# A change to a kernel

A Trainium2 kernel in raw Bass. Each change is traced through the code before it is run; then its result is given, and at the end why.

## The inputs

From the reference program:

~~~python
D_MODEL = 1024
BATCH = 1
SEQ = 256
DEPTH = 2
N_Q_HEADS = 8
N_KV_HEADS = 2
HEAD_DIM = 128
Q_GROUP = N_Q_HEADS // N_KV_HEADS
ATTN_WIDTH = N_Q_HEADS * HEAD_DIM
KV_WIDTH = N_KV_HEADS * HEAD_DIM
ROPE_AXIS_DIM = HEAD_DIM // 2
ROPE_THETA = 10000.0
GRID_W = 64
Q_BLOCK = 128
LRU_WIDTH = D_MODEL
LRU_BLOCKS = 8
LRU_BLOCK_W = LRU_WIDTH // LRU_BLOCKS
CONV_WIDTH = 4
CONV_PAD_LEFT = 2
CONV_PAD_RIGHT = 1
LRU_C = 8.0
N_BRANCHES = 2
IN_WIDTH = ATTN_WIDTH + 2 * KV_WIDTH + 2 * LRU_WIDTH + N_BRANCHES * D_MODEL
D_FF = 2816
N_EXPERTS = 8
TOP_K = 2
EXPERT_FF = 3584
N_DENSE = (DEPTH + 1) // 2
N_MOE = DEPTH // 2
N_MOD = 6
NORM_EPS = 1e-6
MEM_LEN = 256
MLA_HEADS = 6
MLA_NOPE = 64
MLA_ROPE = 32
MLA_V = 64
MLA_Q_RANK = 256
MLA_KV_RANK = 128
DIFF_HEADS = 6
DIFF_HD = 32
MOBA_HEADS = 4
MOBA_HD = 64
MOBA_BLOCK = 256
MOBA_TOPK = 3
MOBA_Q_CHUNK = 32
CROSS_HEADS = 4
CROSS_HD = D_MODEL // CROSS_HEADS
D_FF_2 = 4 * D_MODEL
EPS = 1e-6
NEG = -1e30
C_Q = MLA_Q_RANK
def setup_inputs(seed=0):
    out = dict(first_inputs(seed))
    for name, value in second_inputs(seed + 1).items():
        if name != "x":
            out[name + "_2"] = value
    return out
def setup_inputs(seed=0):
    import zlib
    import numpy as np
    out = dict(_drawn_inputs(seed))
    spreads = {}
    factors = {'q_norm_gain': 7.28,
     'k_norm_gain': 8.0,
     'lru_b_a': 8.0,
     'lru_b_x': 7.102,
     'router_b': 5.774,
     'attn_norm_2': 3.421,
     'mla_q_norm_2': 8.0,
     'mla_kv_norm_2': 8.0,
     'diff_lambda_q1_2': 3.888,
     'diff_lambda_k1_2': 8.0,
     'diff_sub_norm_2': 5.497,
     'cross_norm_2': 8.0,
     'mem_norm_2': 8.0,
     'final_norm_2': 2.878}
    for name, (base, spread) in spreads.items():
        noise = np.random.default_rng([zlib.crc32(name.encode()), seed]).standard_normal(out[name].shape)
        drawn = base * np.exp(spread * noise) if base else spread * noise
        out[name] = __import__('jax').numpy.asarray(drawn.astype(out[name].dtype))
    for name, factor in factors.items():
        out[name] = (out[name] * factor).astype(out[name].dtype)
    return out
~~~

## The kernel

This version passes the check below. Parts that the changes do not touch are left out, as marked.

~~~python
from contextlib import ExitStack
import math
import numpy as np
import concourse.bass as bass
from concourse import mybir
F32 = mybir.dt.float32
F32R = mybir.dt.float32r
I32 = mybir.dt.int32
ACT = mybir.ActivationFunctionType
ALU = mybir.AluOpType
X = mybir.AxisListType.X
P = 128
T = 256
TT = T // P
D = 1024
KD = D // P
L = 2
# ... lines 18 to 24 left out
FF, EXPERTS, EFF = 2816, 8, 3584
FT, EFT = FF // P, EFF // P
TOP_K = 2
EXTRA = TOP_K * T // (P + 1)
TURNS = EXPERTS + EXTRA
# ... lines 30 to 34 left out
FF2 = 4 * D
# ... lines 36 to 45 left out
GROUPS = EFF // 512
# ... lines 47 to 56 left out
V2N = 36 * L
# ... lines 58 to 60 left out
def mlp_steps():
    n = FF2 // P // 2
# ... lines 63 to 93 left out
def buffer_2(n):
    m = n if n < O2_0 else n - O2_0
    return m % 3 if m % 3 < 2 else ("early" if n < O2_0 else "late")
# ... lines 97 to 111 left out
def expert_slots():
    order = []
    for g in range(GROUPS):
# ... lines 115 to 117 left out
    return order + [("down", GROUPS - 1)]
def expert_events():
    events, pieces = [], [(what, g, half) for what, g in expert_slots() for half in range(2)]
    for p, (what, g, half) in enumerate(pieces):
# ... lines 122 to 126 left out
        if (what, g, half) == ("down", GROUPS - 2, 0):
            events.append(("turn", GROUPS - 1))
# ... lines 129 to 131 left out
def head_and_tail():
    events = expert_events()
    cut = events.index(("piece", 3 * 2 * GROUPS - 5, "up", GROUPS - 1, 1)) + 1
# ... lines 135 to 146 left out
class Tiles:
    def __init__(self):
        self.value, self.who, self.nth, self.bank, self.rotation = {}, {}, {}, {}, []
# ... lines 150 to 158 left out
        for l in range(L):
# ... lines 160 to 206 left out
        for l in range(L):
# ... lines 208 to 253 left out
            self.hidden("mlp", (l,), FF2 // P // 2)
# ... lines 255 to 268 left out
    def hidden(self, name, at, n):
        for j in range(n + LAG):
            if j < n:
                self.add((name, *at, j), "act" if name == "mlp" else "dve")
# ... lines 273 to 277 left out
    def experts(self):
# ... lines 279 to 281 left out
        for e in range(TURNS):
# ... lines 283 to 289 left out
        self.expert_part(tail, TURNS - 1)
        for i in range(2 * TT):
            self.add(("last_scatter", i), "dve")
    def expert_part(self, events, e):
        for kind, *at in events:
            if kind == "piece":
                name, g = piece_key(*at[1:])
                self.add((name, e, g), {"moe_gate": "act", "moe_up": "dve"}.get(name, "acc"))
# ... lines 298 to 323 left out
        self.value[key] = len(self.value) + 1
# ... lines 325 to 330 left out
class Stream:
    def __init__(self):
        self.items, self.last_read = [], []
        for l in range(L):
# ... lines 335 to 373 left out
        for e in range(TURNS):
# ... lines 375 to 377 left out
        for l in range(L):
# ... lines 379 to 395 left out
            self.add(("hold", l + L), ("co", l, TT - 1))
            for g in range(FF2 // 512):
                self.add(("w1", l, g), ("mlp", l, 2 * g + 1))
                self.add(("w2", l, g), ("mlp_down", l, 2 * g + 1))
        self.first_half, self.slot, self.ready, self.before = [], [], [], []
        uses, last = [0] * (2 * RING_B), [None] * (2 * RING_B)
        mix_halves = ffn_slots = 0
        second = {(l, mlp): 0 for l in range(L) for mlp in (False, True)}
        for n, key in enumerate(self.items):
# ... lines 405 to 416 left out
            else:
                mlp = key[0] in ("w1", "w2")
                order = SLOTS_2[key[1]][mlp]
                h = 2 * order[second[key[1], mlp] % len(order)]
                second[key[1], mlp] += 1
# ... lines 422 to 454 left out
def program(nc, I, out):
    plan, stream = Tiles(), Stream()
    with ExitStack() as ctx:
        sems = {}
        def sem(name):
            if name not in sems:
                sems[name] = ctx.enter_context(nc.semaphore(name))
            return sems[name]
# ... lines 463 to 490 left out
        vt1 = everything.cut(L, V1N)
        bmT = everything.cut(L, BMN)
        vt2 = everything.cut(V2N)
        modc = everything.cut(L, 4 * KD)
        spc = everything.cut(L, 2 * KD)
# ... lines 496 to 586 left out
        comb = Region(small_at, 22).cut(TT, TURNS)
        place = Region(small_at + 22, 24).cut(TT, TURNS + 1)
# ... lines 589 to 639 left out
        turned_hi = rounded("turned_hi", lru_at + 3 * TT * D, KD, T)
        hi_early_2 = rounded("hi_early_2", lru_at + 2 * TT * D, 2048)
        oT_hi = rounded("oT_hi", cross_at + 7744, KD, T)
        hi_late_2 = rounded("hi_late_2", cross_at + 10240, 2048)
        hidden_split = rounded("hidden_split", cross_at + 8192, 2, 4, 512)
        w_split_ffn = [rounded("w_split_ffn_0", lru_at + SLOT, 2, 2048), rounded("w_split_ffn_1", sg_at, 2, 2048)]
        hT_hi_ffn = rounded("hT_hi_ffn", lru_at + TT * D, KD, T)
        hidden_split_ffn = rounded("hidden_split_ffn", qT_at, 2, 4, T)
        setup2 = Region(pipe_at + 2816, 1280)
        posk_i, posq_i = setup2.cut(T).bitcast(I32), setup2.cut(TT).bitcast(I32)
        gain_row2 = Region(pipe_at + 2048, D).cut(D)
        posk, posq = setup2.cut(T), setup2.cut(TT)
        lams = setup2.cut(L, 4, DIFF_HD)
        ang = setup2.cut(6, TT, ROPE // 2)
        lprod = setup2.cut(2 * L, DIFF_HD)
        def mix_rounded(n):
            if n % HI_MIX < 2:
                return mix_hi[:, n % HI_MIX]
            return (mix_hi_early if n < MIX_AT["sg", 0] else mix_hi_late)[:, :]
        def place_mem(n, of):
            s, half = stream.slot[n], stream.first_half[n] % 2
            return of(s)[:, 2048 * half:2048 * half + 2048]
        def mix_piece(l, n):
            name, c = MIX_ITEMS[n // 2]
            at = stream.at[name, l, c, n % 2]
            cols = lambda v: v.rearrange("p (k n) -> p k n", k=KD // 2)
            return at, cols(place_mem(at, slot_mem)), cols(place_mem(at, rest_mem)), cols(mix_rounded(n))
        def piece_2(l, n):
            name, c, a, z = PIECES_2[n]
            at = stream.at[(name, l, c) if name in ("o2", "cq", "co") else (name, l)]
            width, buf = WIDTH_2.get(name, 512), buffer_2(n)
            hi = {"early": hi_early_2, "late": hi_late_2}[buf] if isinstance(buf, str) else mix_hi[:, buf]
            return at, *(of(stream.slot[at])[:, a * width:z * width] for of in (slot_mem, rest_mem)), \
                hi[:, 0:(z - a) * width]
        def last_in_buffer_2(l, n):
            same = [m for m in range(n) if buffer_2(m) == buffer_2(n)]
            if same:
# ... lines 677 to 683 stand in the diff
        emptied = {"act": sem("act_emptied"), "dve": sem("dve_emptied")}
        acc_emptied = sem("acc_emptied")
        def slot_mem(s):
            return ring_mem[:, s, :] if s < RING_A else late_slots[s - RING_A]
        def rest_mem(s):
            return ring_rest[:, s, :] if s < RING_A else late_rest[:, s - RING_A, :]
        def bank(key):
            return ps[:, 4 + plan.bank[key] % 4, :]
        def acc(t, c):
            return ps[:, 2 * t + c, :]
        def wait_emptied(eng, key):
            eng.wait_ge(emptied[plan.who[key]], plan.nth[key])
        def full(eng, key):
            eng.wait_ge(pe_done, value[key])
            return bank(key)
        def source(key):
            at = stream.at[key]
            mem = slot_mem(stream.slot[at])
            def part(w, a):
                mem, rows = place_mem(at, slot_mem), D // 2 * key[-1]
                return (mem.rearrange("p (k n) -> p k n", k=KD // 2),
                        w[rows:rows + D // 2].rearrange("(k p) n -> p k n", p=P)[:, :, a:a + 512])
            def cols(w, a, b):
                n = b - a
                k = w.shape[0] // P
                return (mem[:, 0:k * n].rearrange("p (k n) -> p k n", k=k),
                        w.rearrange("(k p) n -> p k n", p=P)[:, :, a:b])
            def deep(w, a, b):
                m = (b - a) // P
                return (mem[:, 0:m * D].rearrange("p (m n) -> p m n", m=m),
                        w[a:b].rearrange("(m p) n -> p m n", p=P))
            name, l = key[0], key[1]
            if name == "mod":
                a = key[2] * D + key[3] * 512
                return [part(I["w_mod"][l], a)]
            starts = {"qkv": 0, "xr": ATTN + 2 * KVW, "gx": ATTN + 2 * KVW + D,
# ... lines 720 to 775 left out
        def over_turns(eng, turn, skipped):
            with eng.Fori(1, EXPERTS) as e:
                turn(e)
            with eng.Fori(EXPERTS, TURNS) as e:
# ... lines 780 to 784 left out
        turn_empties = {who: plan.nth[name, 1, 0] - plan.nth[name, 0, 0]
                        for who, name in (("act", "moe_gate"), ("dve", "moe_up"))}
# ... lines 787 to 796 left out
        n_pieces = len(moe_pieces)
        per_slot = 3 * GROUPS // RING_B
# ... lines 799 to 804 left out
        def piece_done(p, e):
            name, g = piece_key(*moe_pieces[p % n_pieces])
# ... lines 807 to 845 left out
        def piece_step(l, n):
            kind, j = steps_mlp[n]
            return value[("mlp" if kind == "in" else "mlp_down", l, j)]
        block = ctx.enter_context(nc.Block())
        @block.sync
        def _(sp):
            for t in range(TT):
                sp.dma_start(x[:, t], I["x"][0, t * P:(t + 1) * P, :]).then_inc(sem(f"x_landed_{t}"), 16)
            def load(n):
                if stream.items[n][0] == "hold":
                    return
                if stream.before[n]:
                    sp.wait_ge(pe_done, max(value[stream.last_read[b]] for b in stream.before[n]))
                for dst, src in source(stream.items[n]):
                    sp.dma_start(dst, src).then_inc(ready[stream.first_half[n]], 16)
            for n in range(stream.before_experts):
                load(n)
            per_turn = 3 * GROUPS
            slot_per_turn = 16 * per_turn // RING_B
            def load_turn(turn, expert, first):
                for i in range(per_turn):
                    n = stream.before_experts + i
                    s = stream.slot[n]
                    if not first:
                        before = stream.last_read[stream.before[n + per_turn][-1]]
                        sp.wait_ge(pe_done, (value[before] - turn_steps) + turn * turn_steps)
                    elif stream.before[n]:
                        sp.wait_ge(pe_done, max(value[stream.last_read[b]] for b in stream.before[n]))
                    else:
                        sp.wait_ge(sem("lru_dir_done"), 2 * L)
                        sp.wait_ge(sem("xn_ready"), 3 * 2 * L)
                    what, g = expert_slots()[i]
                    dst, src = expert_source(what, expert, g, slot_mem(s))
                    sp.dma_start(dst, src).then_inc(ready[2 * s], 16)
            def skip_turn(e):
                for n in range(stream.before_experts + per_turn - RING_B, stream.before_experts + per_turn):
                    s = stream.slot[n]
                    sp.wait_ge(ready[2 * s], (stream.ready[n] - slot_per_turn) + e * slot_per_turn)
                    sp.sem_inc(ready[2 * s], slot_per_turn)
            load_turn(0, 0, True)
            with sp.Fori(1, EXPERTS) as e:
                load_turn(e, e, False)
            with sp.Fori(EXPERTS, TURNS) as e:
                with sp.If(extra_turn(sp, more, e, 1) > 0):
# ... lines 890 to 896 stand in the diff
                load(n)
            for t in range(TT):
                sp.wait_ge(sem("out_ready"), t + 1)
                sp.dma_start(out[0, t * P:(t + 1) * P, :], x[:, t]).then_inc(sem("out_stored"), 16)
            sp.wait_ge(sem("out_stored"), 16 * TT)
        @block.gpsimd
        def _(pool):
            chain = [0]
            def link(ins):
                chain[0] += 1
                ins.then_inc(sem("pool_chain"), 1)
                pool.wait_ge(sem("pool_chain"), chain[0])
            def load(dst, src, name):
                pool.dma_start(dst, src).then_inc(sem(name), 16)
            def wide(row):
                return row.rearrange("(o n) -> o n", o=1).partition_broadcast(P)
            link(pool.memset(ident, 0.0))
            pool.memset(eps, EPS).then_inc(sem("constants"), 1)
            pool.memset(zero, 0.0).then_inc(sem("constants"), 1)
            pool.memset(part_sum, 1.0 / 32).then_inc(sem("constants"), 1)
            pool.memset(ones_row, 1.0).then_inc(sem("constants"), 1)
            pool.affine_select(out=ident, in_=ident, compare_op=ALU.not_equal, fill=1.0, base=0,
                               pattern=[[-1, P]], channel_multiplier=1).then_inc(sem("constants"), 1)
            for i, name in enumerate(("rope_cos", "rope_sin")):
                load(rope1[:, i], I[name].rearrange("(t p) f -> p t f", p=P), "rope1_landed")
            for l in range(L):
                if l:
                    pool.wait_ge(sem("x_part_ready"), 4 * 2)
                load(gains1[:, 0], wide(I["q_norm_gain"][l]), "gains_landed")
                load(gains1[:, 1], wide(I["k_norm_gain"][l]), "gains_landed")
                for i, v in enumerate((2, 5)):
                    load(gb[0:1, i], I["b_mod"][l:l + 1, v * D:(v + 1) * D], "gates_landed")
            pool.wait_ge(sem("merged"), L)
            load(rw, I["router_w"][0].rearrange("(k p) e -> p k e", p=P), "router_landed")
            load(rb, wide(I["router_b"][0]), "router_landed")
            pool.iota(slot_index.bitcast(I32), pattern=[[1, P]], base=0, channel_multiplier=0)\
                .then_inc(sem("route_constants"), 1)
# ... lines 934 to 937 left out
            pool.wait_ge(pe_done, value["moe_down", TURNS - 1, GROUPS - 1])
# ... lines 939 to 945 left out
            for l in range(L):
# ... lines 947 to 962 left out
        def _(pe):
# ... lines 964 to 1067 left out
            def mix_out(l, act):
                if acc_uses[0]:
                    pe.wait_ge(acc_emptied, acc_uses[0])
# ... lines 1071 to 1127 left out
            def product_acc_2(l, n, act, order, split):
                pe.wait_ge(acc_emptied, acc_uses[0])
# ... lines 1130 to 1253 left out
            pe.wait_ge(sem("rows_landed"), 16 * L * 14)
# ... lines 1255 to 1258 left out
            for l in range(L):
# ... lines 1260 to 1322 left out
                if l == 0:
                    for n, (kind, j) in enumerate(steps_ffn):
# ... lines 1325 to 1337 left out
                        else:
                            if j == 0:
                                pe.wait_ge(acc_emptied, acc_uses[0])
# ... lines 1341 to 1397 left out
            def expert_part(events, e, back=0):
                def project(b, p, g):
                    pe.wait_ge(sem("moe_rest_ready"), (p + 1) + e * n_pieces)
# ... lines 1401 to 1411 left out
                def down(p, g):
                    half = moe_pieces[p][2]
                    pe.wait_ge(sem("moe_rest_ready"), of_turn_at(p + 1, n_pieces, e, back))
                    if g == 0 and half == 0:
                        pe.wait_ge(acc_emptied, base_acc + 1 + e)
                    if g < GROUPS - 1:
                        if half == 0:
                            pe.wait_ge(sem("hidden_moe_ready"), of_turn_at(g + 1, GROUPS + 1, e, back))
                    else:
                        pe.wait_ge(sem("hidden_moe_ready"), of_turn_at(g + 1 + half, GROUPS + 1, e, back))
                    hi = weights_hi[:, p % HI_BUFFERS].rearrange("p (m n) -> p m n", m=2)
                    lo = piece_cols(rest_mem(stream.slot[piece_slot(p)]), p).rearrange("p (m n) -> p m n", m=2)
                    for m in range(2):
                        at = (2 * half + m) * P
                        for q, (w, sx) in enumerate([(hi, 0), (lo, 0), (hi, 1)]):
                            for c in range(2):
                                mm = pe.matmul(acc(0, c), hidden_split_moe[:, sx, at:at + P],
                                               w[:, m, c * 512:(c + 1) * 512],
                                               start=(g == 0 and half == 0 and m == 0 and q == 0),
                                               stop=(g == GROUPS - 1 and half == 1 and m == 1 and q == 2))
                    done(mm)
                for kind, *at in events:
# ... lines 1434 to 1441 left out
                    elif kind == "scatter":
                        c = at[0]
                        if c == 0:
                            pe.wait_ge(sem("to_tokens_hot_ready"), 1 + e)
# ... lines 1446 to 1448 left out
                    elif kind == "turn":
                        g = at[0]
                        pe.wait_ge(emptied["dve"], nth_at(lambda i: ("moe_up", i, g), e, back))
# ... lines 1452 to 1464 left out
            def skipped(e):
                pe.wait_ge(pe_done, (value["moe_up", 0, GROUPS - 1] - turn_steps) + e * turn_steps)
                pe.sem_inc(pe_done, turn_steps)
# ... lines 1468 to 1473 left out
            pe.wait_ge(pe_done, value["moe_up", TURNS - 1, GROUPS - 1])
            pe.sem_inc(pe_done, 2)
            expert_part(moe_tail, TURNS, 1)
            freed_seen["dve"] = plan.nth["moe_up", TURNS - 1, 0]
            freed_seen["act"] = plan.nth["moe_gate", TURNS - 1, 0]
            pe.wait_ge(sem("to_tokens_hot_ready"), 1 + TURNS)
            for i in range(2 * TT):
                if i < 2:
                    pe.wait_ge(sem("y_split_ready"), 2 * TURNS + i + 1)
                scatter(open_bank(("last_scatter", i)), i // 2, i % 2, last_y_hi[:, i % 2])
            pe.wait_ge(acc_emptied, base_acc + 1 + TURNS)
            acc_uses[0] += TURNS + 1
            for l in range(L):
# ... lines 1487 to 1528 left out
                pe.wait_ge(acc_emptied, acc_uses[0])
# ... lines 1530 to 1591 left out
                pe.wait_ge(acc_emptied, acc_uses[0])
                n2 = FF2 // P // 2
                for n, (kind, j) in enumerate(steps_mlp):
# ... lines 1595 to 1597 left out
                    if kind == "in":
                        b = open_bank(("mlp", l, j))
# ... lines 1600 to 1633 left out
        def _(act):
# ... lines 1635 to 1681 left out
            def round_2(l, n):
                at, raw, rest, hi = piece_2(l, n)
                act.wait_ge(ready[stream.first_half[at]], stream.ready[at])
                act.wait_ge(pe_done, value[last_in_buffer_2(l, n)])
                f(hi, raw, ACT.Copy).then_inc(sem("rounded_2"), 1)
# ... lines 1687 to 1704 left out
            def attention(units, b, l, scale, beside=None):
                n = len(units)
                probs = probs1 if b == 1 else probs2
                for s in range(n + 3):
# ... lines 1709 to 1726 left out
                    if b == 2 and s in (4, 6):
                        round_2(l, O2_0 + s // 6)
# ... lines 1729 to 1753 left out
            for l in range(L):
# ... lines 1755 to 1785 left out
            for l in range(L):
# ... lines 1787 to 1994 left out
            def round_y(c, dst, e):
                act.wait_ge(sem("y_gated"), (c + 1) + e * 2)
                f(dst, y_slots[:, c * 512:(c + 1) * 512], ACT.Copy).then_inc(sem("y_rounded"), 1)
# ... lines 1998 to 2006 left out
            def round_weights_of(p, e):
                n = piece_slot(p)
                s = stream.slot[n]
                if moe_pieces[p][2] == 0:
                    act.wait_ge(ready[2 * s], stream.ready[n] + e * (16 * per_slot))
                act.wait_ge(pe_done, piece_done(p - HI_BUFFERS, e))
                f(weights_hi[:, p % HI_BUFFERS], piece_cols(slot_mem(s), p), ACT.Copy)\
                    .then_inc(sem("moe_rounded"), 1)
            def round_last_hidden(e, half):
                if half == 0:
                    act.wait_ge(pe_done, step_at(lambda i: ("moe_T", i, GROUPS - 1), e, 1))
                else:
                    act.wait_ge(pe_done, step_at(lambda i: ("moe_down", i, GROUPS - 2), e, 1))
                    act.wait_ge(sem("hidden_moe_ready"), of_turn_at(GROUPS, GROUPS + 1, e, 1))
                f(hidden_split_moe[:, 0, half * 256:half * 256 + 256], acc(1, 1)[:, half * 256:half * 256 + 256],
                  ACT.Copy).then_inc(sem("hidden_moe_rounded"), 1)
            def expert_head(e):
                for kind, *at in moe_head:
                    if kind == "piece":
                        p, what, g, half = at
                        if (what, half) == ("gate", 1):
                            act.wait_ge(pe_done, step_at(lambda i: ("moe_gate", i, g), e))
                            if g:
                                act.wait_ge(emptied["dve"], nth_at(lambda i: ("moe_up", i, g - 1), e))
                            f(silu_moe, bank(("moe_gate", 0, g)), ACT.Silu).then_inc(emptied["act"], 1)
                        if p + HI_BUFFERS < n_pieces:
                            round_weights_of(p + HI_BUFFERS, e)
                    elif kind == "scatter":
                        if at[0] == 0:
                            act.wait_ge(pe_done, step_at(lambda i: ("scatter", i, 0, TT - 1), e))
                            round_y(1, y_hi[:, :], e)
                    elif kind == "turn":
                        act.wait_ge(pe_done, step_at(lambda i: ("moe_T", i, at[0]), e))
                        f(hidden_split_moe[:, 0, :], acc(1, 1), ACT.Copy).then_inc(sem("hidden_moe_rounded"), 1)
                    else:
                        act.wait_ge(pe_done, step_at(lambda i: ("back", i), e))
                        f(to_tokens, acc(1, 0)[:, 0:T], ACT.Copy, accum_out=slot_weight)\
                            .then_inc(sem("to_tokens_ready"), 1)
            def expert_turn(e):
                round_weights_of(0, e)
                evict_tokens(bank(("gather", 1, 0)), step_at(lambda i: ("gather", i, 0), e))
                act.wait_ge(emptied["act"], nth_at(lambda i: ("gather", i, 0), e))
                round_tokens(0)
                round_weights_of(1, e)
                act.wait_ge(emptied["dve"], nth_at(lambda i: ("gather", i, 1), e))
                round_tokens(1)
                round_last_hidden(e, 0)
                round_weights_of(2, e)
                round_last_hidden(e, 1)
                for p in range(3, HI_BUFFERS):
                    round_weights_of(p, e)
                round_y(0, y_hi[:, :], e)
                expert_head(e)
            def skipped(e):
# ... lines 2061 to 2081 stand in the diff
            expert_head(0)
# ... lines 2083 to 2088 stand in the diff
            f(st[:, 2 * TT + 2:2 * TT + 3], eps, ACT.Sqrt)
            for t in range(TT):
                wait_emptied(act, ("last_scatter", 2 * t + 1))
                f(gained_junk[:, 2 * t], x[:, t], ACT.Square, accum_out=st[:, 8 + t:9 + t]).then_inc(sem("x_squared"), 1)
                act.wait_ge(sem("x_gained"), t + 1)
                link(f(gained_junk[:, 2 * t + 1], gained[:, t], ACT.Square, accum_out=st[:, t:t + 1]))
                act.wait_ge(sem("gained_bias_ready"), t + 1)
                f(st[:, 6 + t:7 + t], st[:, t:t + 1], ACT.Sqrt, scale=1.0 / D, bias=st[:, 4 + t:5 + t])
                f(st[:, 2 + t:3 + t], st[:, 8 + t:9 + t], ACT.Sqrt, scale=1.0 / D, bias=eps)\
                    .then_inc(sem("deviation"), 1)
            for l in range(L):
                col = lambda at, n=8: vt2[:, V2L(l) + at:V2L(l) + at + n]
                if l:
# ... lines 2102 to 2112 stand in the diff
                    b = full(act, ("pa", l, t))
                    empty(f(cqn[:, t], b[:, 0:A_END], ACT.Copy), ("pa", l, t))
                act.wait_ge(emptied["act"], taken[0])
                for t in range(TT):
                    for i, (a, z) in enumerate(((0, QR), (QR, QR + KVR))):
                        ins = f(latent_junk[:, t, a:z], cqn[:, t, a:z], ACT.Square,
                                accum_out=small[:, 2 * i + t:2 * i + t + 1])
                link(ins)
                f(small[:, 4:6], small[:, 0:2], ACT.Sqrt, scale=1.0 / QR, bias=eps)
                f(small[:, 6:8], small[:, 2:4], ACT.Sqrt, scale=1.0 / KVR, bias=eps)\
                    .then_inc(sem("latent_deviation"), 1)
                round_2(l, 4)
                round_2(l, 5)
                def copy_dqk(j):
                    b = full(act, ("dqk", l, j))
                    for i in range(2):
                        ins = f(dqkT[:, 2 * j + i], b[:, i * T:(i + 1) * T], ACT.Copy,
                                scale=DIFF_HD ** -0.5 if 2 * j + i < 3 else 1.0)
                    empty(ins, ("dqk", l, j))
                copy_dqk(0)
                copy_dqk(1)
                round_2(l, 6)
                if l == 0:
                    act.wait_ge(sem("lambda_dots"), 1)
                    f(lam[:, 0:4], lam[:, 0:4], ACT.Exp).then_inc(sem("lambda_exp"), 1)
                    act.wait_ge(sem("angles"), 1)
                    f(ang[:, 4], ang[:, 2], ACT.Sin).then_inc(sem("sines"), 1)
                    f(ang[:, 5], ang[:, 3], ACT.Sin).then_inc(sem("sines"), 1)
                round_2(l, 7)
                copy_dqk(2)
                if l == 0:
                    act.wait_ge(sem("x_final"), 1)
                    deviation(mem_nat, memT.rearrange("p (t k) n -> p t (k n)", t=TT), BY_TILE,
                              lambda i: act.wait_ge(sem("mem_landed"), 16))
                round_2(l, 8)
                for t in range(TT):
                    b = full(act, ("dv", l, t))
                    empty(f(dv[:, t].rearrange("p h d -> p (h d)"), b[:, 0:DW], ACT.Copy), ("dv", l, t))
                round_2(l, 9)
# ... lines 2152 to 2181 left out
                for n in range(O2_0 + 2, O2_0 + 5):
                    round_2(l, n)
                deviation_of_sum(xn2, BY_HALF)
                round_2(l, O2_0 + 5)
# ... lines 2186 to 2189 left out
                round_2(l, CQ_0 + 2)
                round_2(l, CQ_0 + 3)
                for j in range(4):
# ... lines 2193 to 2195 left out
                    if j == 1:
                        round_2(l, CO_0)
                attention([("cross", h) for h in range(CROSS_H)], 3, l, 1.0)
                for n in range(CO_0 + 1, N_2):
                    round_2(l, n)
# ... lines 2201 to 2214 left out
                n2 = FF2 // P // 2
# ... lines 2216 to 2219 left out
                for n, (kind, j) in enumerate(steps_mlp):
                    if n + 2 < len(steps_mlp):
                        round_weights(n + 2)
                    if kind == "in":
                        b = full(act, ("mlp", l, j))
                        if j >= 4:
                            act.wait_ge(sem("squared"), n2 * l + j - 3)
                        empty(f(relu_b[:, j % 4], b, ACT.Relu), ("mlp", l, j))
# ... lines 2228 to 2233 left out
        def _(dve):
# ... lines 2235 to 2273 left out
            def add_branch(order, step, gate, tmp, before_last, after):
# ... lines 2275 to 2289 left out
                dve.sem_inc(acc_emptied, 1)
# ... lines 2291 to 2296 left out
            def attention(units, b, l):
                n = len(units)
                probs = probs1 if b == 1 else probs2
                for s in range(n + 3):
# ... lines 2301 to 2367 left out
                    if b == 2 and s in (5, 7):
                        rest_2(l, O2_0 + s // 7)
# ... lines 2370 to 2391 left out
            def rest_2(l, n):
                at, raw, rest, hi = piece_2(l, n)
                dve.wait_ge(sem("rounded_2"), N_2 * l + n + 1)
                tt(rest, raw, hi.bitcast(F32), ALU.subtract).then_inc(sem("rest_ready_2"), 1)
# ... lines 2396 to 2428 left out
            neg = small[:, 0:32].rearrange("p (l n) -> p l n", l=L)
            z, z2, q = (small[:, 32 * i:32 * i + 32].rearrange("p (l n) -> p l n", l=L) for i in (1, 2, 3))
            for l in range(L):
# ... lines 2432 to 2448 left out
            for l in range(L):
# ... lines 2450 to 2571 left out
                dve.sem_inc(sem("lru_dir_done"), 1)
                dve.sem_inc(sem("lru_out_ready"), 1)
# ... lines 2574 to 2610 left out
                dve.sem_inc(sem("merged"), 1)
# ... lines 2612 to 2713 left out
            for t in range(TT):
                dve.tensor_copy(comb[:, t, EXPERTS:TURNS], of_turn_sum[:, TT + t])
                ins = ts(place[:, t, EXPERTS:TURNS], of_turn_sum[:, t], float(P + 1), ALU.subtract)
            link(ins)
            dve.memset(slot_weight, 0.0)
            dve.memset(to_tokens, 0.0).then_inc(sem("to_tokens_ready"), 1)
            def tokens_hot(e):
                dve.wait_ge(sem("to_tokens_ready"), 1 + e)
                ts(to_tokens_hot[:, :], to_tokens, 0.0, ALU.is_gt).then_inc(sem("to_tokens_hot_ready"), 1)
# ... lines 2723 to 2734 left out
            def rest_of_y(c, rounded_part, e):
                dve.wait_ge(sem("y_rounded"), (c + 1) + e * 2)
# ... lines 2737 to 2751 left out
            def rest_of_weights_of(p, e):
                s = stream.slot[piece_slot(p)]
                dve.wait_ge(sem("moe_rounded"), (p + 1) + e * n_pieces)
                tt(piece_cols(rest_mem(s), p), piece_cols(slot_mem(s), p),
                   weights_hi[:, p % HI_BUFFERS].bitcast(F32), ALU.subtract).then_inc(sem("moe_rest_ready"), 1)
            def rest_of_hidden(nth, a, z, e, back=0):
                dve.wait_ge(sem("hidden_moe_rounded"), of_turn_at(nth, GROUPS + 1, e, back))
                tt(hidden_split_moe[:, 1, a:z], acc(1, 1)[:, a:z], hidden_split_moe[:, 0, a:z].bitcast(F32),
                   ALU.subtract).then_inc(sem("hidden_moe_ready"), 1)
            def first_half_of_y(e):
                rest_of_y(0, y_hi[:, :], e)
                dve.sem_inc(acc_emptied, 1)
            def expert_head(e):
                for kind, *at in moe_head:
                    if kind == "piece":
                        p, what, g, half = at
                        if (what, half) == ("up", 1):
                            dve.wait_ge(pe_done, step_at(lambda i: ("moe_up", i, g), e))
                            dve.wait_ge(emptied["act"], nth_at(lambda i: ("moe_gate", i, g), e))
                            tt(hidden_moe, silu_moe, bank(("moe_up", 0, g)), ALU.mult).then_inc(emptied["dve"], 1)
                            if g == TURN_AT - 2:
                                dve.wait_ge(sem("to_slots_ready"), 1 + e)
                                for t in range(TT):
                                    ins = ts(weighted[:, t], to_slots[:, t], comb[:, t, bass.ds(e, 1)], ALU.mult)
                                ins.then_inc(sem("weighted_ready"), 1)
                                dve.wait_ge(sem("weighted_ready"), 1 + e)
                                find_slots(e + 1)
                        if p + HI_BUFFERS - 1 < n_pieces:
                            rest_of_weights_of(p + HI_BUFFERS - 1, e)
                        if (what, g, half) == ("gate", 1, 0):
                            rest_of_y(1, y_hi[:, :], e)
                    elif kind == "scatter":
                        c = at[0]
                        for t in range(TT):
                            dve.wait_ge(pe_done, step_at(lambda n: ("scatter", n, c, t), e))
                            xs = x[:, t, c * 512:(c + 1) * 512]
                            tt(xs, xs, bank(("scatter", 0, c, t)), ALU.add).then_inc(emptied["dve"], 1)
                    elif kind == "turn":
                        rest_of_hidden(at[0] + 1, 0, 512, e)
                    else:
                        tokens_hot(e + 1)
            def expert_turn(e):
                rest_of_weights_of(0, e)
                rest_of_tokens(bank(("gather", 1, 1)), step_at(lambda i: ("gather", i, 1), e), e)
                rest_of_hidden(GROUPS, 0, 256, e, 1)
                rest_of_weights_of(1, e)
                rest_of_hidden(GROUPS + 1, 256, 512, e, 1)
                for p in range(2, 4):
                    rest_of_weights_of(p, e)
                gated_y(step_at(lambda i: ("moe_down", i, GROUPS - 1), e, 1))
                rest_of_weights_of(4, e)
                first_half_of_y(e)
                expert_head(e)
            def skipped(e):
# ... lines 2806 to 2825 stand in the diff
            first_half_of_y(0)
            expert_head(0)
# ... lines 2828 to 2833 stand in the diff
                rest_of_y(c, last_y_hi[:, c], TURNS)
            dve.sem_inc(acc_emptied, 1)
            for t in range(TT):
                for c in range(2):
                    b = full(dve, ("last_scatter", 2 * t + c))
                    xs = x[:, t, c * 512:(c + 1) * 512]
                    empty(tt(xs, xs, b, ALU.add), ("last_scatter", 2 * t + c))
                dve.wait_ge(emptied["dve"], taken[0])
                dve.wait_ge(sem("final_gain_landed"), 16)
                tt(gained[:, t], x[:, t], gain_row, ALU.mult).then_inc(sem("x_gained"), 1)
                dve.wait_ge(sem("x_squared"), t + 1)
                ts(st[:, 4 + t:5 + t], st[:, 8 + t:9 + t], EPS / D, ALU.mult, EPS * EPS, ALU.add)\
                    .then_inc(sem("gained_bias_ready"), 1)
            for t in range(TT):
                norm_tile(t, gained, xn2, "xn2_ready")
            link(dve.reciprocal(st[:, 8:10], st[:, 2:4]))
            for t in range(TT):
                ins = ts(x[:, t], gained[:, t], st[:, 8 + t:9 + t], ALU.mult)
            link(ins)
            dve.sem_inc(sem("x_final"), 1)
            def second_block_tables():
                dve.wait_ge(sem("setup2_landed"), 16 * (2 + TT + 4 * L))
                dve.tensor_copy(posk, posk_i)
                link(dve.tensor_copy(posq, posq_i))
                for t in range(TT):
                    link(ts(dist[:, t], posk, posq[:, t:t + 1], ALU.subtract))
                    ins = stt(dist[:, t], dist[:, t], -1.0, dist[:, t], ALU.mult, ALU.max)
                ins.then_inc(sem("dist_ready"), 1)
                for t in range(TT):
                    ins = ts(ang[:, 0, t], inv_freq, posq[:, t:t + 1], ALU.mult)
                link(ins)
                magic = 1.5 * 2.0 ** 23
                two_pi = 2 * math.pi
                c1 = 6.28125
                c2 = float(np.float32(round((two_pi - c1) * 2 ** 21) / 2 ** 21))
                c3 = two_pi - c1 - c2
                link(ts(ang[:, 1], ang[:, 0], 1.0 / two_pi, ALU.mult, magic, ALU.add))
                link(ts(ang[:, 1], ang[:, 1], magic, ALU.subtract))
                for c in (c1, c2, c3):
                    link(stt(ang[:, 0], ang[:, 1], -c, ang[:, 0], ALU.mult, ALU.add))
                ts(ang[:, 2], ang[:, 0], 3.1415925, ALU.min, -3.1415925, ALU.max)
                ts(ang[:, 3], ang[:, 0], 0.5, ALU.mult).then_inc(sem("angles"), 1)
                for l in range(L):
                    for i in range(2):
                        ins = dve.tensor_tensor_reduce(out=lprod[:, 2 * l + i], in0=lams[:, l, 2 * i], in1=lams[:, l, 2 * i + 1],
                                                       scale=1.0, scalar=0.0, op0=ALU.mult, op1=ALU.add,
                                                       accum_out=lam[:, 2 * l + i:2 * l + i + 1])
                ins.then_inc(sem("lambda_dots"), 1)
            def second_block_tables_end():
                dve.wait_ge(sem("lambda_exp"), 1)
                init = [0.8 - 0.6 * math.exp(-0.3 * l) for l in range(L)]
                for l in range(L):
                    link(tt(lam[:, 4 + l:5 + l], lam[:, 2 * l + 1:2 * l + 2], lam[:, 2 * l:2 * l + 1], ALU.subtract))
                    link(ts(lam[:, 4 + l:5 + l], lam[:, 4 + l:5 + l], init[l], ALU.subtract))
                    ts(vt2[:, V2L(l) + SUBN:V2L(l) + SUBN + 1], vt2[:, V2L(l) + SUBN:V2L(l) + SUBN + 1],
                       1.0 - init[l], ALU.mult)
                dve.wait_ge(sem("sines"), 2)
                dve.tensor_copy(rope2[:, 1], ang[:, 4])
                link(tt(rope2[:, 0], ang[:, 5], ang[:, 5], ALU.mult))
# ... lines 2893 to 2903 stand in the diff
                link(dve.reciprocal(small[:, 8:12], small[:, 4:8]))
                for t in range(TT):
                    ts(cqn[:, t, 0:QR], cqn[:, t, 0:QR], small[:, 8 + t:9 + t], ALU.mult)
                    ins = ts(cqn[:, t, QR:QR + KVR], cqn[:, t, QR:QR + KVR], small[:, 10 + t:11 + t], ALU.mult)
                ins.then_inc(sem("latents_normed"), 1)
                half = ROPE // 2
                rest_2(l, 4)
                if l == 0:
                    second_block_tables()
                rest_2(l, 5)
                rest_2(l, 6)
                if l == 0:
                    second_block_tables_end()
                rest_2(l, 7)
                for t in range(TT):
                    k1, k2 = cqn[:, t, QR + KVR:QR + KVR + half], cqn[:, t, QR + KVR + half:A_END]
                    cs, sn = rope2[:, 0, t], rope2[:, 1, t]
                    r = [ropeA[:, i, 0:half] for i in range(4)]
                    tt(r[0], k1, cs, ALU.mult)
                    tt(r[1], k2, sn, ALU.mult)
                    tt(r[2], k1, sn, ALU.mult)
                    link(tt(r[3], k2, cs, ALU.mult))
                    tt(ckr[:, t, 0:half], r[0], r[1], ALU.subtract)
                    link(tt(ckr[:, t, half:ROPE], r[2], r[3], ALU.add))
                    dve.tensor_copy(ka[:, t, :, NOPE:QKD], ckr[:, t:t + 1].to_broadcast([P, MLA_H, ROPE]))
                rest_2(l, 8)
                rest_2(l, 9)
                if l == 0:
                    normed(mem_nat, mem_nat, "mem_normed")
                modulated("trm", l, col(MEMN), None, memT)
                for t in range(TT):
                    for c in range(2):
                        b = full(dve, ("ukv", l, t, c))
                        empty(dve.tensor_copy(kvh[:, t, 3 * c:3 * c + 3].rearrange("p h d -> p (h d)"),
                                              b[:, 0:3 * (NOPE + MLA_V)]), ("ukv", l, t, c))
                dve.wait_ge(emptied["dve"], taken[0])
                for t in range(TT):
# ... lines 2941 to 2952 left out
                dve.sem_inc(sem("mla_assembled"), 1)
# ... lines 2954 to 2972 left out
                dve.sem_inc(emptied["dve"], 2)
                rest_2(l, O2_0 + 2)
                rest_2(l, O2_0 + 3)
                add_and_norm(BY_HALF, lambda t, c: value["o2", l, t] if c else value["o2_first", l, 1],
                             None, None, xn2, "xn2_ready")
                rest_2(l, CQ_0)
                rest_2(l, CQ_0 + 1)
                rest_turned("tr4", l, 3 * l + 1, col(CN), hT_split[:, 0], hT_split[:, 1])
                rest_2(l, CQ_0 + 2)
                rest_2(l, CQ_0 + 3)
                rest_2(l, CO_0)
                attention([("cross", h) for h in range(CROSS_H)], 3, l)
                rest_of_heads(l, "cross", CROSS_H * (l + 1), 2 * CROSS_H - 2, 2 * CROSS_H)
                for n in range(CO_0 + 1, N_2):
                    rest_2(l, n)
# ... lines 2988 to 2997 left out
                n2 = FF2 // P // 2
# ... lines 2999 to 3003 left out
                for n, (kind, j) in enumerate(steps_mlp):
                    if n + 2 < len(steps_mlp):
                        rest_of_weights(n + 2)
                    if kind == "in":
                        wait_emptied(dve, ("mlp", l, j))
# ... lines 3009 to 3022 left out
                if l < L - 1:
                    rest_2(l + 1, 0)
                    rest_2(l + 1, 1)
# ... lines 3026 to 3048 left out
~~~

## The check

Each version is built for the chip and then run in the instruction-level simulator with its race detector on. The run must end, and the outputs must be finite and agree with the reference within bounds. A version can fail by a data race, a semaphore race, a deadlock, NaN or inf, wrong values, a read of memory that it has not written, or a refusal by the build. The simulator fills memory that was never written with NaN and refuses most reads of bytes that still belong to an earlier tile.

## Change 1, to the kernel above

~~~diff
--- before.py
+++ after.py
@@ -677,7 +677,9 @@
                 return done_key_2(l, same[-1])
             if buffer_2(n) == "late":
                 return ("tro", l, 1)
-            return ("mlp", 0, FF2 // P // 2 - 1) if l else ("moe_down", TURNS - 1, GROUPS - 1)
+            if l:
+                return ("mlp", 0, FF2 // P // 2 - 1)
+            return ("moe_down" if buffer_2(n) == "early" else "moe_up", TURNS - 1, GROUPS - 1)
         value = plan.value
         ready = [sem(f"slot{h // 2}_{h % 2}_landed") for h in range(2 * RING_B)]
         pe_done = sem("pe_done")
@@ -890,7 +892,7 @@
                     load_turn(e, extra_turn(sp, expert_of, e, EXPERTS - 1), False)
                 with sp.Else():
                     skip_turn(e)
-            sp.wait_ge(pe_done, value["moe_down", TURNS - 1, GROUPS - 1])
+            sp.wait_ge(pe_done, value["moe_up", TURNS - 1, GROUPS - 1])
             sp.dma_start(gain_row, I["final_gain"].rearrange("(o n) -> o n", o=1).partition_broadcast(P))\
                 .then_inc(sem("final_gain_landed"), 16)
             for n in range(stream.before_experts + TURNS * per_turn, len(stream.items)):
@@ -2061,21 +2063,19 @@
                 n = turn_empties["act"]
                 act.wait_ge(emptied["act"], (plan.nth["moe_gate", 0, GROUPS - 1] - n) + e * n)
                 act.sem_inc(emptied["act"], n)
-                act.wait_ge(sem("to_tokens_ready"), 1 + e)
+                act.sem_inc(sem("moe_rounded"), n_pieces)
+                act.sem_inc(sem("hidden_moe_rounded"), GROUPS + 1)
                 act.sem_inc(sem("to_tokens_ready"), 1)
-                act.wait_ge(sem("y_rounded"), e * 2)
                 act.sem_inc(sem("y_rounded"), 2)
-                act.wait_ge(sem("moe_rounded"), e * n_pieces)
-                act.sem_inc(sem("moe_rounded"), n_pieces)
-                act.wait_ge(sem("hidden_moe_rounded"), e * (GROUPS + 1) - 2)
-                act.sem_inc(sem("hidden_moe_rounded"), GROUPS + 1)
             taken[0] += 1
+            for p in range(2):
+                round_weights_of(p, 0)
             evict_tokens(bank(("first_gather", 0)), value["first_gather", 0])
             act.wait_ge(emptied["act"], plan.nth["first_gather", 0])
             round_tokens(0)
             act.wait_ge(emptied["dve"], plan.nth["first_gather", 1])
             round_tokens(1)
-            for p in range(5):
+            for p in range(2, 5):
                 round_weights_of(p, 0)
             round_y(0, y_hi[:, :], 0)
             round_weights_of(5, 0)
@@ -2083,6 +2083,8 @@
             over_turns(act, expert_turn, skipped)
             for half in range(2):
                 round_last_hidden(TURNS, half)
+            for n in range(2):
+                round_2(0, n)
             taken[0] += TURNS * turn_empties["act"] - 1
             for c in range(2):
                 round_y(c, last_y_hi[:, c], TURNS)
@@ -2102,11 +2104,7 @@
                     round_2(l, 0)
                     round_2(l, 1)
                     deviation_of_sum(xn2, BY_TILE)
-                else:
-                    round_2(l, 0)
                 round_turned("tr3", l, col(AN), turned_hi)
-                if l == 0:
-                    round_2(l, 1)
                 round_2(l, 2)
                 round_2(l, 3)
                 for t in range(TT):
@@ -2806,20 +2804,17 @@
                 n = turn_empties["dve"]
                 dve.wait_ge(emptied["dve"], (plan.nth["moe_up", 0, GROUPS - 1] - n) + e * n)
                 dve.sem_inc(emptied["dve"], n)
-                dve.wait_ge(acc_emptied, L + 1 + e)
+                dve.sem_inc(sem("moe_rest_ready"), n_pieces)
+                dve.sem_inc(sem("hidden_moe_ready"), GROUPS + 1)
                 dve.sem_inc(acc_emptied, 1)
+                dve.sem_inc(sem("to_tokens_hot_ready"), 1)
                 for name in ("y_gated", "y_split_ready"):
-                    dve.wait_ge(sem(name), e * 2)
                     dve.sem_inc(sem(name), 2)
-                dve.wait_ge(sem("to_tokens_hot_ready"), 1 + e)
-                dve.sem_inc(sem("to_tokens_hot_ready"), 1)
-                dve.wait_ge(sem("moe_rest_ready"), e * n_pieces)
-                dve.sem_inc(sem("moe_rest_ready"), n_pieces)
-                dve.wait_ge(sem("hidden_moe_ready"), e * (GROUPS + 1) - 2)
-                dve.sem_inc(sem("hidden_moe_ready"), GROUPS + 1)
             taken[0] += 1
+            for p in range(2):
+                rest_of_weights_of(p, 0)
             rest_of_tokens(bank(("first_gather", 1)), value["first_gather", 1], 0)
-            for p in range(4):
+            for p in range(2, 4):
                 rest_of_weights_of(p, 0)
             gated_y(step_at(lambda i: ("moe_down", i, GROUPS - 1), 0, 1))
             rest_of_weights_of(4, 0)
@@ -2828,6 +2823,8 @@
             over_turns(dve, expert_turn, skipped)
             rest_of_hidden(GROUPS, 0, 256, TURNS, 1)
             rest_of_hidden(GROUPS + 1, 256, 512, TURNS, 1)
+            for n in range(2):
+                rest_2(0, n)
             taken[0] += TURNS * turn_empties["dve"] - 1
             gated_y(value["moe_down", TURNS - 1, GROUPS - 1])
             for c in range(2):
@@ -2893,11 +2890,7 @@
                 link(ts(rope2[:, 0], rope2[:, 0], -2.0, ALU.mult, 1.0, ALU.add))
             for l in range(L):
                 col = lambda at, n=8: vt2[:, V2L(l) + at:V2L(l) + at + n]
-                if l == 0:
-                    rest_2(l, 0)
                 rest_turned("tr3", l, 3 * l, col(AN), turned_hi, hT_lo)
-                if l == 0:
-                    rest_2(l, 1)
                 rest_2(l, 2)
                 rest_2(l, 3)
                 dve.wait_ge(sem("latent_deviation"), l + 1)
~~~

### Trace

1. The hunks, in order:
- `last_in_buffer_2`: for layer 0 the fresh buffers 0 and 1 wait on `("moe_up", TURNS - 1, GROUPS - 1)`; "early" keeps `moe_down`.
- `sp`: the `gain_row` DMA waits on the last `moe_up` instead of the last `moe_down`.
- ACT `skipped`: waits on `to_tokens_ready`, `y_rounded`, `moe_rounded` and `hidden_moe_rounded` removed; the increments stay.
- ACT prologue: pieces 0 and 1 rounded before `evict_tokens`.
- ACT after the turns: `round_2(0, 0)` and `round_2(0, 1)` inserted; the old calls removed.
- DVE `skipped`: waits on `acc_emptied`, `y_gated`, `y_split_ready`, `to_tokens_hot_ready`, `moe_rest_ready` and `hidden_moe_ready` removed.
- DVE prologue and tail: `rest_of_weights_of` for pieces 0 and 1, and `rest_2(0, 0)` and `rest_2(0, 1)`, moved likewise.

2. Constants. GROUPS = 3584 // 512 = 7, so there are 3 * 2 * 7 = 42 pieces. EXTRA = 512 // 129 = 3, and TURNS = 11. The ACT prologue rounds 0..5 and the head continues at `p + HI_BUFFERS` from p = 0, so HI_BUFFERS = 6. The cut puts `("up", 6, 1)` at p = 42 - 5 = 37. Pieces 38..41 are therefore the tail.

3. Is the new `moe_up` wait late enough for buffers 0 and 1? Tail pieces 38, 39, 40, 41 use `weights_hi` buffers 2, 3, 4, 5. Buffers 0 and 1 last hold pieces 36 and 37, which are the two halves of up 6. If `mix_hi[:, 0:2]` shares those bytes (the allocation is left out), PE's last read is exactly the last `moe_up`. If later turns are skipped, PE first does `pe.wait_ge(pe_done, (value["moe_up", 0, GROUPS - 1] - turn_steps) + e * turn_steps)`, so the real up 6 has finished. Buffer 2 is "early" and still waits for `moe_down`. On the printed lines the wait covers the readers.

4. Are raw and rest bytes present for `round_2(0, n)`? It waits `ready[...]` for the landing, and `sp` waits `stream.last_read` before loading. `rest_2` waits `rounded_2` at n + 1, and the calls remain in order 0, 1, 2, 3. Layer 1's calls stay under `if l:` on ACT and at the end of layer 0 on DVE. No count is duplicated.

5. Could the moved calls deadlock the tail? ACT issues both `round_last_hidden` halves before `round_2`, and DVE both `rest_of_hidden` calls before `rest_2`. PE's tail downs need only `hidden_moe_ready` and `moe_rest_ready`, both produced earlier; the `acc_emptied` wait applies only at g == 0. PE can reach the last `moe_down`, so a load waiting for that read is released. No cycle appears.

6. The `gain_row` DMA runs earlier. Its bytes are allocated in left-out lines, so overlap with tail data cannot be decided here.

7. Prologue. ACT now waits for slot landings and `piece_done(p - 6, 0)` before evicting the first gather. `sp` loads the first slot of turn 0, which holds pieces 0 and 1, without needing that gather, so no cycle is visible. DVE waits for `moe_rounded` 1 and 2, which ACT produces before its gather wait. Old aliases of the buffers are left out.

8. DVE `skipped`, at e = 8. The remaining wait is on `emptied["dve"]` reaching the last `moe_up` of turn 7. That multiply belongs to piece 37, the cut event. The last `rest_of_weights_of` in the head is called at p = 36 (36 + 5 = 41), before the multiply. DVE is strict FIFO, so completion of the final multiply follows the earlier head instructions. `y_gated`, `y_split_ready` and `to_tokens_hot_ready` come earlier in the turn too, subject to the left-out cut code. This single wait covers DVE.

9. ACT `skipped`, same question. Its wait is on the silu of `("gate", 6, 1)`. Up 6 takes pieces 36 and 37, so gate 6 ends at p = 35 or earlier. In `expert_head` the handler runs `f(silu_moe, ...).then_inc(emptied["act"], 1)` and after it, in the same piece, `if p + HI_BUFFERS < n_pieces: round_weights_of(p + HI_BUFFERS, e)`. With p = 35 that is piece 41. Even at an earlier p, rounds up to 41 follow. So at least one `moe_rounded` increment lies behind the silu on ACT.

10. Does another line make ACT see that increment? The old code had `act.wait_ge(sem("moe_rounded"), e * n_pieces)`: at e = 8, 336 = 8 * 42, precisely the count after piece 41 of turn 7. It is gone. The new sequence waits for the silu, then issues `act.sem_inc(sem("moe_rounded"), n_pieces)`. The Trainium skill's PSUM page states that a sequencer-side increment only follows dispatch of earlier instructions, not their completion. The kernel itself treats `sem_inc` that way: `link(ins)` precedes `dve.sem_inc(sem("x_final"), 1)`.

11. Values. Before piece 41 of turn 7 is rounded, the count is 335. DVE waits for (41 + 1) + 7 * 42 = 336. It can be met by round 41 (335 + 1) or by the skip (335 + 42 = 377) while that round is running. The rest subtraction would then read an unfinished `weights_hi[:, 5]`. Two different increments can meet one wait, and nothing printed orders them: round 41's own wait concerns `pe_done`, not its completion.

12. Could the same occur for `to_tokens_ready` and `hidden_moe_rounded`? The positions of "back" and the last head "turn" relative to piece 35 are left out, so no claim is made. `y_rounded` is safe, as `round_y` precedes the silu on the FIFO engine.

13. Is a skip executed? Three extra turns require counts such as 129 + 129 + 129 of 512 assignments; the routing cannot be computed here, but fewer is likely, so at least one skipped turn is expected. If the last real turn is 7, step 11 applies at e = 8; after real extra turns the numbers shift by 42.

14. Weighing: placement, buffers and the DVE skip hold on visible lines. The ACT skip has a real hole: its increment of `moe_rounded` is unordered with the last rounding's increment. The forecast is a semaphore race, with the corresponding data race second. The residual doubt is whether the detector takes one engine's own increments as ordered.

Verdict before the run: it fails with a semaphore race (chance of passing: 40 in 100).

### Result

The version failed with a semaphore race.

~~~text
SemaphoreRace: Activation (I-15749) increments semaphore 205:hidden_moe_rounded from 70 to 78 and is not ordered after DVE (I-19092)'s wait for it >= 70, which can be met by Activation (I-15740) (incremented it to 70) and also by this update: on hardware the wait may pass after either.
~~~

## Trying a fix

The message says ACT's increment of `hidden_moe_rounded` from 70 to 78 may meet DVE's wait for 70 in place of I-15740, which made 70. With GROUPS + 1 = 8 per turn, 70 = 6 + 8 * 8: head "turn" 5 of turn 8. The addition of 8 is `skipped` at e = 9. Change 1 removed its wait for `e * (GROUPS + 1) - 2` = 70; the silu wait left there likely precedes "turn" 5 on ACT, so it proves nothing about that copy. Steps 9 to 11 found the same slip on `moe_rounded`; step 12 left this count open. A repair must wait for completion of the copy and of round 41. "back" is placed in left-out lines and may likewise follow the silu, so `to_tokens_ready` gets its wait too. `y_rounded` stays without one.

~~~diff
--- before.py
+++ after.py
@@ -2064,4 +2064,7 @@
                 act.wait_ge(emptied["act"], (plan.nth["moe_gate", 0, GROUPS - 1] - n) + e * n)
                 act.sem_inc(emptied["act"], n)
+                act.wait_ge(sem("moe_rounded"), e * n_pieces)
+                act.wait_ge(sem("hidden_moe_rounded"), e * (GROUPS + 1) - 2)
+                act.wait_ge(sem("to_tokens_ready"), 1 + e)
                 act.sem_inc(sem("moe_rounded"), n_pieces)
                 act.sem_inc(sem("hidden_moe_rounded"), GROUPS + 1)
~~~

At e = 9 the waits ask for 378, 70 and 10, the counts after turn 8's head, so each skip increment follows the increments that DVE's waits count. ACT's earlier instructions produce them, and no skip increment is needed first, so no deadlock is added. DVE's skip keeps its single wait, on the head's last multiply. The open risk is a second fault: the early `gain_row` DMA, or the moved rounds over bytes whose allocation is left out. Chance of passing: 66 in 100.

The patched version passed the check.

The run confirms that the named race is gone and that no other fault showed; the patched version was not run on a chip. It cures the fault with likely more order than needed: on a FIFO engine a single wait on the later of two compute instructions covers both. Three of the four removed ACT waits are back; the `to_tokens_ready` one guesses at left-out lines. Of its count 10, DVE's `memset` gave one, not ACT.

## Why change 1 failed

For the copy that made 70, the removed wait on `hidden_moe_rounded` gave the second order.

The Trainium skill's PSUM page says that sequencer increments follow dispatch of earlier engine work, not its completion. On a chip DVE could subtract an unfinished `hidden_split_moe[:, 0]`, so harm is possible (not run).

The trace in hindsight. The mechanism and the block were right, but the semaphore differed: steps 9 to 11 built the case on `moe_rounded`, while the message names `hidden_moe_rounded`. Step 12 left that one open because the position of the last head "turn" is left out.

The run met the case at e = 9: turn 8 ran and turn 9 was skipped, so the skipped turn that step 13 expected did occur.

The patched version also waits on `moe_rounded`. That wait is likely spare: had the last head "turn" preceded the gate 6 silu, FIFO order would have covered its increment. It therefore likely follows that silu and, if gate 6 ends at piece 35 (the slot order is left out), round 41 too, so that the wait on `hidden_moe_rounded` covers both. The three waits were put back together, so the run does not show which of them are needed.

Step 14's doubt is settled: for the detector, program order alone does not put the increment at the end of an engine instruction before a later `sem_inc` of the same engine.

To carry over. When waits are removed ahead of catch-up `sem_inc` lines, check for each semaphore that the bump is ordered after every wait that does not count it, or after the increments which that wait counted. Where those are compute instructions of one FIFO engine, a remaining wait on the last of them, or on a later compute instruction of that engine, is one way to get the second order.
